# A change to a kernel

A Trainium2 kernel in Tile. Each change is traced through the code before it is run; then its result is given, and at the end why.

## The inputs

From the reference program:

~~~python
D_MODEL = 1024
BATCH = 1
SEQ = 256
DEPTH = 2
HEAD_DIM = 64
HEADS_PER_GROUP = 8
DILATION_GROUPS = ((128, 1), (512, 4), (2048, 16))
N_GROUPS = len(DILATION_GROUPS)
N_ATTN_HEADS = N_GROUPS * HEADS_PER_GROUP
QKV_WIDTH = N_ATTN_HEADS * HEAD_DIM
ATTN_OUT = HEADS_PER_GROUP * HEAD_DIM
CONV_WIDTH = D_MODEL
CONV_K = 3
D_FF = ((8 * D_MODEL // 3) + 127) // 128 * 128
IN_WIDTH = 3 * QKV_WIDTH + 3 * CONV_WIDTH + 2 * D_MODEL
NUM_BUCKETS = 32
MAX_DISTANCE = 2048
BLOCK = 128
N_SUB = 3
EPS = 1e-6
NEG_INF = -1e30
DEPTH_2 = 1
CHUNK = 64
N_HEADS = 16
N_KV_HEADS = 4
WINDOW = 128
WINDOW_CHUNKS = WINDOW // CHUNK
N_BUCKETS = 32
MAX_DISTANCE_2 = 128
LRU_WIDTH = D_MODEL
LRU_BLOCKS = 16
LRU_BLOCK = LRU_WIDTH // LRU_BLOCKS
CONV_WIDTH_2 = 4
LRU_C = 8.0
D_FF_2 = 2816
RMS_EPS = 1e-6
Q_W = N_HEADS * HEAD_DIM
KV_W = N_KV_HEADS * HEAD_DIM
IN_W = Q_W + 2 * KV_W + 2 * LRU_WIDTH
N_BRANCHES = 2
NEG_INF_2 = -1e30
_drawn_inputs = setup_inputs
def setup_inputs(seed=0):
    out = dict(first_inputs(seed))
    for name, value in second_inputs(seed + 1).items():
        if name != "x":
            out[name + "_2"] = value
    return out
def setup_inputs(seed=0):
    import zlib
    import numpy as np
    out = dict(_drawn_inputs(seed))
    spreads = {}
    factors = {'rg_a_b_2': 4.374, 'attn_sinks_2': 8.0, 'ffn2_post_g_2': 3.552}
    for name, (base, spread) in spreads.items():
        noise = np.random.default_rng([zlib.crc32(name.encode()), seed]).standard_normal(out[name].shape)
        drawn = base * np.exp(spread * noise) if base else spread * noise
        out[name] = __import__('jax').numpy.asarray(drawn.astype(out[name].dtype))
    for name, factor in factors.items():
        out[name] = (out[name] * factor).astype(out[name].dtype)
    return out
~~~

## The kernel

This version passes the check below. Parts that the changes do not touch are left out, as marked.

~~~python
from contextlib import ExitStack
import concourse.bass as bass
import concourse.tile as tile
from concourse import mybir
from concourse._compat import with_exitstack
from concourse.masks import make_identity
F32 = mybir.dt.float32
F32R = mybir.dt.float32r
AF = mybir.ActivationFunctionType
ALU = mybir.AluOpType
AX = mybir.AxisListType
D = 1024
S = 256
DFF = 2816
NF = DFF // 128
EPS = 1e-6
NEG = -1e30
NBUF_RAW = 3
NBUF_W = 5
LEAD = NBUF_W - 1
N_SPECIAL = 12
PCOL = {}
_n = 0
for _name, _w in [
    ("ada_b", 144), ("norm_g", 48), ("final_g", 8), ("conv_w", 48),
    ("pre0", 8), ("pre1", 8), ("pre2", 8), ("post0", 8), ("post1", 8), ("post2", 8),
    ("conv_w_2", 32), ("conv_b_2", 8), ("rg_a_b", 8), ("rg_x_b", 8), ("lam", 8),
    ("b_gate", 16), ("sinks", 16),
]:
    PCOL[_name] = (_n, _n + _w)
    _n += _w
NPAR = _n
TABLE = (0, 0, 1, 2, 3)
def strip_cols(g):
    return slice(256 * g, 256 * g + (256 if g < 4 else 384))
def _ffn_order(i):
    o = []
    for f in range(4 if i == 0 else 0, NF):
        o += [("g", i, f), ("u", i, f)]
    return o + [("d", i, j) for j in range(NF)]
def _mix1_order(l):
    o = [("in", l, 60 + i) for i in range(16)]
    for p in range(4):
        if p % 2 == 0:
            o += [("v", l, g, p // 2, half) for g in range(3) for half in range(2)]
        o += [("in", l, 12 + 4 * g + p) for g in range(3)]
        o += [("in", l, 4 * g + p) for g in range(3)]
    for i in range(8):
        o += [("in", l, 44 + i), ("in", l, 52 + i), ("in", l, 36 + i)]
    o += [("ao", l, i) for i in range(4)]
    o += [("co", l, i) for i in range(8)]
    o += [("wo", l, i) for i in range(8)]
    return o
MIX2_SECOND = [(w[0], int(w[1])) for w in
               "x0 g0 x1 g1 x2 x3 g2 x4 x5 g3 r0 x6 x7 g4 g5 g6 r1 g7".split()]
def _mix2_order():
    o = [("in2", 20 + i) for i in range(8)]
    for kind, i in MIX2_SECOND:
        o.append({"x": ("in2", 12 + i), "g": ("gt", 8 + i), "r": ("rg", i)}[kind])
    o += [("v2", 0), ("v2", 1), ("in2", 8), ("in2", 9)]
    o += [("in2", i) for i in range(8)] + [("gt", i) for i in range(8)]
    o += [("ao2", i) for i in range(8)]
    o += [("lo", i) for i in range(8)]
    o += [("wo2", i) for i in range(8)]
    return o
def _start_order():
    o = []
    for k in range(8):
        o += [("a", 0, 8 + k), ("a", 0, k), ("s", k)]
    return o
def weight_order():
    subs = [(l, s) for l in range(2) for s in range(3)]
    main, ends, extra, busy = [], [], [], set()
    for i, (l, s) in enumerate(subs):
        part = _mix1_order(l) if s == 1 else _ffn_order(2 * l + s // 2)
        ends.append(len(main) + len(part) - (8 if s == 1 else NF))
        busy.update(range(len(main) - 2, len(main) + 14))
        if s == 1:
            busy.update(range(ends[-1] - 9, ends[-1] + 8))
        main += part
        kinds = [(l, s, 2)]
        if i + 1 < len(subs):
            kinds += [(*subs[i + 1], 1), (*subs[i + 1], 0)]
        mods = [[("a", kl, ks * 24 + kind * 8 + j) for j in range(8)] for kl, ks, kind in kinds]
        if i == 0:
            mods = [[t for pair in zip(*mods[:2]) for t in pair], mods[2]]
        extra.append(sum(mods, []))
    at = {}
    free = range(2, ends[0] + NF - 6)
    for j, t in enumerate(extra[0]):
        at.setdefault(free[j * len(free) // len(extra[0])], []).append(t)
    free = [p for p in range(ends[0] + NF, ends[-1] - 6) if p not in busy]
    todo, credit = sum(extra[1:], []), 0.0
    for n, p in enumerate(free):
        due, rate = -(len(sum(extra[1:], [])) - len(todo)), 0.0
        for end, part in zip(ends[1:], extra[1:]):
            due += len(part)
            left = sum(1 for q in free[n:] if q < end - 6)
            if due > 0:
                rate = max(rate, due / left)
        credit += rate
        while todo and credit > 0.999:
            at.setdefault(p, []).append(todo.pop(0))
            credit -= 1.0
    assert not todo
    out = _start_order()
    for i, m in enumerate(main):
        out += [m] + at.get(i, [])
    return out + _ffn_order(4) + _mix2_order() + _ffn_order(5)
@with_exitstack
def tile_two_blocks(ctx: ExitStack, tc: tile.TileContext, wts, xT, cvec, par, tabs, onehot, smask, out):
    nc = tc.nc
    ctx.enter_context(tc.manual_schedule())
    order = weight_order()
    one = ctx.enter_context(tc.tile_pool(name="one", bufs=1))
    rawp = ctx.enter_context(tc.tile_pool(name="rawp", bufs=NBUF_RAW))
    wp = ctx.enter_context(tc.tile_pool(name="wp", bufs=NBUF_W))
    tp = ctx.enter_context(tc.tile_pool(name="tp", bufs=2))
    dramp = ctx.enter_context(tc.tile_pool(name="dramp", bufs=1, space=bass.MemoryType.DRAM))
    psp = ctx.enter_context(tc.tile_pool(name="psp", bufs=1, space=bass.MemoryType.PSUM))
    uid = [0]
    def name(s):
        uid[0] += 1
        return f"{s}_{uid[0]}"
    banks = [list(range(8)), []]
    def psum(label="x"):
        ring = banks[label == "at"]
        ring.append(ring.pop(0))
        return psp.tile([128, 512], F32, tag=f"ps{ring[-1]}", name=name(f"ps_{label}"))
    def divide_banks(n):
        every = banks[0] + banks[1]
        banks[:] = [every[:8 - n], every[8 - n:]]
    def temp(tag, cols=S, bufs=2, dt=F32):
        bufs = 9 if tag == "w" else bufs
        return tp.tile([128, cols], dt, tag=tag, name=name(tag), bufs=bufs)
    x = one.tile([128, 8, S], F32, tag="x", name="x")
    prm = one.tile([128, NPAR], F32, tag="prm", name="prm")
    cs = one.tile([128, D], F32, tag="cs", name="cs")
    modr = one.tile([128, 144], F32, tag="modr", name="modr")
    eff = one.tile([128, 144], F32, tag="eff", name="eff")
    ident = one.tile([128, 128], F32, tag="ident", name="ident")
    ones = one.tile([128, 128], F32, tag="ones", name="ones")
    epst = one.tile([128, 1], F32, tag="epst", name="epst")
    a6 = one.tile([128, 8], F32, tag="a6", name="a6")
    pg = one.tile([128, 24], F32, tag="pg", name="pg")
    spc = one.tile([128, 8], F32, tag="spc", name="spc")
    pga = one.tile([128, 16], F32, tag="pga", name="pga")
    nsink = one.tile([128, 16], F32, tag="nsink", name="nsink")
    hb = one.tile([128, 16], F32, tag="hb", name="hb")
    junk = one.tile([128, 1], F32, tag="junk", name="junk")
    U = [one.tile([128, 3 + S], F32, tag=f"U{i}", name=f"U{i}") for i in range(3)]
    strips = dramp.tile([48, 384], F32, tag="strips", name="strips")
    def P(n, i=None, w=1):
        a, b = PCOL[n]
        return prm[:, a:b] if i is None else prm[:, a + i:a + i + w]
    def blocks(t, n=S):
        return t.rearrange("p (k n) -> p k n", n=n)
    AREA = {"D0": 16, "D1": 18, "D2": 16, "D3": 13, "D4": 8, "D5": 16, "S0": 8}
    def area(tag, cols, dt=F32):
        assert cols <= AREA[tag] * S
        return one.tile([128, cols], dt, tag=tag, name=name(tag))
    V, A = nc.vector, nc.scalar
    def f32(ap):
        return ap.bitcast(F32)
    pending = []
    def later(f):
        pending.append(f)
    def slot():
        now, pending[:] = pending[:], []
        for f in now:
            f()
    def flush():
        while pending:
            slot()
    def split(hi, lo, src):
        A.activation(hi, src, AF.Copy)
        later(lambda: V.tensor_tensor(lo, src, f32(hi), op=ALU.subtract))
    class Stream:
        def __init__(self):
            self.raw, self.ready, self.free = {}, {}, []
            self.dma = self.done = self.pos = 0
            self.late = None
        def load(self):
            if 2 * self.dma < len(order):
                t = rawp.tile([128, 2048], F32, tag="raw", name=f"raw{self.dma}")
                nc.sync.dma_start(t, wts[self.dma])
                self.raw[self.dma] = t
                self.dma += 1
        def prep(self):
            i = self.done
            src = self.raw[i // 2][:, (i % 2) * 1024:(i % 2 + 1) * 1024]
            key = order[i]
            if key[0] == "a":
                col = key[1] * 72 + key[2]
                self.finish()
                V.scalar_tensor_tensor(src, src, 1.0, cs, op0=ALU.mult, op1=ALU.mult,
                                       accum_out=modr[:, col:col + 1])
                if key[1] == 0 and key[2] < 48 and key[2] // 8 != 5:
                    self.modulate(0, key[2] // 24, key[2] % 24 // 8, key[2] % 8, 1)
                elif key[2] % 8 == 7:
                    self.modulate(key[1], key[2] // 24, key[2] % 24 // 8, 0, 8)
            else:
                hi = wp.tile([128, 1024], F32R, tag="whi", name=f"whi{i}")
                lo = wp.tile([128, 1024], F32R, tag="wlo", name=f"wlo{i}")
                A.activation(hi, src, AF.Copy)
                self.ready[i] = (hi, lo)
                self.finish()
                self.late = (i, hi, lo, src)
            self.done += 1
            if i % 2 == 1 or self.done == len(order):
                self.free.append(i // 2)
            while self.free and (self.late is None or self.late[0] // 2 != self.free[0]):
                self.raw.pop(self.free.pop(0))
                self.load()
        def finish(self):
            if self.late is not None:
                _, hi, lo, src = self.late
                V.tensor_tensor(lo, src, f32(hi), op=ALU.subtract)
                self.late = None
        def modulate(self, l, sub, kind, j, w):
            c = l * 72 + sub * 24 + kind * 8 + j
            e = eff[:, c:c + w]
            V.tensor_tensor(e, modr[:, c:c + w], P("ada_b", c, w), op=ALU.add)
            if kind == 1:
                V.scalar_tensor_tensor(e, e, 1.0, P("norm_g", (l * 3 + sub) * 8 + j, w), op0=ALU.add, op1=ALU.mult)
            if kind == 2 and sub != 1:
                V.tensor_scalar(e, e, 0.5, None, op0=ALU.mult)
        def next(self, key):
            while order[self.pos][0] == "a":
                self.pos += 1
            assert order[self.pos] == key, (order[self.pos], key)
            i = self.pos
            lead = LEAD if i >= START else 0
            while self.done < len(order):
                j = self.done
                n = sum(1 for q in range(i + 1, j + 1) if order[q][0] != "a")
                if j > i and (n > lead or lead == 0):
                    break
                self.prep()
            if self.late is not None and self.late[0] == i:
                self.finish()
            self.pos += 1
            hi, lo = self.ready.pop(i)
            return hi.rearrange("p (k n) -> p k n", n=128), lo.rearrange("p (k n) -> p k n", n=128)
    START = len(_start_order())
    ws = Stream()
    hooks = []
    def run_hooks():
        if hooks:
            try:
                next(hooks[0])
            except StopIteration:
                hooks.pop(0)
    def drain_hooks():
        while hooks:
            run_hooks()
    held = {}
    def mm(key, nk, n, src, last=None):
        slot()
        xh, xl, cols = src[:3]
        ps = psum("".join(map(str, key)) + f"n{n}")
        def product(k, w, wl, xh=xh, xl=xl, cols=cols, o=0, done=True):
            a, b = ps[:, o:o + cols], ps[:, o:o + S]
            nc.tensor.matmul(a, w, xh[:, k, :cols], start=k == 0, stop=False)
            nc.tensor.matmul(b, w, xl[:, k, :S], start=False, stop=False)
            nc.tensor.matmul(a, wl, xh[:, k, :cols], start=False, stop=k == nk - 1)
        ws_, rest = [], []
        for k in range(nk):
            b = n * nk + k
            kk = key + (b // 8,)
            if b % 8 == 0 or kk not in held:
                held.clear()
                held[kk] = ws.next(kk)
            hi, lo = held[kk]
            w = hi[:, b % 8], lo[:, b % 8]
            ws_.append(w)
            if last is not None and k == nk - 1:
                rest.append(lambda: product(nk - 1, *ws_[-1]))
            else:
                product(k, *w)
        if last is not None:
            for f in last:
                f()
            if not last:
                last += rest
                run_hooks()
                return ps
            for f in rest:
                f()
        if len(src) > 3:
            if src[5] is not None:
                src[5]()
            for k in range(nk):
                product(k, *ws_[k], src[3], src[4], S, S)
        run_hooks()
        return ps
    class Norm:
        pass
    cur = Norm()
    def rstd_of(acc, tag):
        ps = psum()
        nc.tensor.matmul(ps[:, :S], ones, acc, start=True, stop=True)
        r0, v, t = temp("w"), temp("w"), temp("w")
        r = temp(tag, bufs=1)
        A.activation(r0, ps[:, :S], AF.Abs_reciprocal_sqrt, bias=epst, scale=1.0 / D)
        V.tensor_scalar(v, ps[:, :S], 1.0 / D, EPS, op0=ALU.mult, op1=ALU.add)
        V.tensor_tensor(t, r0, r0, op=ALU.mult)
        V.scalar_tensor_tensor(t, t, -0.5, v, op0=ALU.mult, op1=ALU.mult)
        V.scalar_tensor_tensor(r, t, 1.5, r0, op0=ALU.add, op1=ALU.mult)
        return r
    def preload_root():
        A.activation(junk, epst, AF.Abs_reciprocal_sqrt)
    def square_sum(acc, src, n, scale=None):
        kw = {} if scale is None else {"scale": scale}
        if n == 0:
            A.activation(acc, src, AF.Square, **kw)
            return
        sq = temp("w")
        A.activation(sq, src, AF.Square, **kw)
        later(lambda: V.tensor_tensor(acc, acc, sq, op=ALU.add))
    def enter_start(gain, shift, final=None, by_block=False):
        nonlocal cur
        cur = Norm()
        cur.gain, cur.shift, cur.final = gain, shift, final
        cur.special = 18 if by_block else N_SPECIAL
        cur.double, cur.rstd, cur.waiting = None, None, []
        cur.cols = S + 2 if shift is not None else S
        cur.acc = temp("acc", bufs=1)
        if final is not None:
            cur.acc2 = temp("acc2", bufs=1)
        cur.XH = blocks(one.tile([128, 8 * (S + 2)], F32R, tag="XH", name=name("XH")), S + 2)
        cur.XL = blocks(area("S0", 2048, F32R))
    def enter_shift(n, w):
        sh = cur.shift[:, n:n + w]
        V.tensor_copy(cur.XH[:, n:n + w, S], sh)
        V.tensor_tensor(cur.XH[:, n:n + w, S + 1], sh, f32(cur.XH[:, n:n + w, S]), op=ALU.subtract)
    def enter_block(n, sums=True):
        A.activation(cur.XH[:, n, :S], x[:, n], AF.Copy, scale=cur.gain[:, n:n + 1])
        c = cur
        later(lambda: V.scalar_tensor_tensor(c.XL[:, n], x[:, n], c.gain[:, n:n + 1], f32(c.XH[:, n, :S]),
                                             op0=ALU.mult, op1=ALU.subtract))
        if sums:
            enter_sums(n)
    def enter_sums(n):
        square_sum(cur.acc, x[:, n], n)
        if cur.final is not None:
            square_sum(cur.acc2, x[:, n], n, cur.final[:, n:n + 1])
    def bc(r, n=2):
        return r[:, None, :].to_broadcast([128, n, S])
    def norm_chain():
# ... lines 351 to 357 left out
        else:
# ... lines 359 to 363 left out
            V.tensor_tensor(a2, t, ps[:, :S], op=ALU.mult)
            r0, v, r2 = temp("w"), temp("w"), temp("w")
            A.activation(r0, a2, AF.Abs_reciprocal_sqrt, bias=epst, scale=1.0 / D)
            V.tensor_scalar(v, a2, 1.0 / D, EPS, op0=ALU.mult, op1=ALU.add)
            V.tensor_tensor(t, r0, r0, op=ALU.mult)
            V.scalar_tensor_tensor(t, t, -0.5, v, op0=ALU.mult, op1=ALU.mult)
            V.scalar_tensor_tensor(r2, t, 1.5, r0, op0=ALU.add, op1=ALU.mult)
            c.rstd = temp("rstd", bufs=1)
            V.tensor_tensor(c.rstd, r2, c.rx, op=ALU.mult)
# ... lines 373 to 375 left out
        for n in range(8):
# ... lines 377 to 383 left out
            else:
                split(c.HH[:, n], c.HL[:, n], z)
            yield
        if c.final is not None:
# ... lines 388 to 390 left out
    def when_normed(f):
        if cur.rstd is None:
            cur.waiting.append(f)
        else:
            f()
    def source(i):
        if cur.double and i < 2:
            return (*cur.double, cur.middle if i == 0 else None)
        if i < cur.special:
            return (cur.XH, cur.XL, cur.cols)
        return (cur.HH, cur.HL, S)
# ... lines 402 to 476 left out
    def ffn(i, leave):
# ... lines 478 to 481 left out
        class Act:
            def __init__(self, first):
                self.at = st[first:first + NF]
            def __getitem__(self, idx):
                t, k = self.at[idx[1]]
                return t[:, k, idx[2]] if len(idx) > 2 else t[:, k]
        AH, AL = Act(0), Act(NF)
        def evacuate(f, pgt, put):
# ... lines 490 to 493 left out
            def product():
                a = temp("w")
                if bv is None:
                    V.tensor_tensor(a, v, sl, op=ALU.mult)
                else:
                    V.scalar_tensor_tensor(a, v, bv, sl, op0=ALU.add, op1=ALU.mult)
                split(AH[:, f], AL[:, f], a)
            later(product)
        if i == 0:
# ... lines 503 to 521 left out
        def f(n, ps):
            if n == 0:
                enter_start(*nxt)
            to = temp("w") if restore else x[:, n]
            V.scalar_tensor_tensor(to, ps[:, :S], gate[:, n:n + 1], x[:, n], op0=ALU.mult, op1=ALU.add)
            if restore:
                A.activation(x[:, n].rearrange("p (t b) -> p b t", b=2), to.rearrange("p (b t) -> p b t", b=2), AF.Copy)
            enter_block(n)
            if n == 6:
                preload_root()
            if n == 7 and cur.shift is not None:
                enter_shift(0, 8)
# ... lines 534 to 536 left out
        def finish(r, after):
            for m in range(0, 8, 2):
                fm, xm = st["f"][:, m:m + 2], x[:, m:m + 2]
                V.tensor_tensor(fm, fm, bc(r), op=ALU.mult)
                V.tensor_tensor(xm, xm, fm, op=ALU.add)
                after(m)
# ... lines 543 to 546 left out
            def after(m):
                for j in range(m, m + 2):
                    A.activation(c.XH[:, j, :S], x[:, j], AF.Copy, scale=c.gain[:, j:j + 1])
                for f in held_back:
                    f()
                held_back[:] = [lambda j=j: V.scalar_tensor_tensor(
                    c.XL[:, j], x[:, j], c.gain[:, j:j + 1], f32(c.XH[:, j, :S]),
                    op0=ALU.mult, op1=ALU.subtract) for j in range(m, m + 2)]
                for j in range(m, m + 2):
                    enter_sums(j)
# ... lines 557 to 587 left out
    def softmax_rows(lg, nm, rb):
        n = len(lg)
        sm = temp("sm", 4, 3)
        for e in range(n):
            A.activation(lg[e], lg[e], AF.Exp, bias=nm[:, e:e + 1], scale=-1.0, accum_out=sm[:, e:e + 1])
        V.reciprocal(sm[:, :n], sm[:, :n])
        V.tensor_copy(rb.rearrange("p (e d) -> p e d", d=64), sm[:, :n, None].to_broadcast([128, n, 64]))
    def transposes(pairs, dst, rb=None):
        n = len(pairs)
        pairs = pairs + ([rb[:, :128], rb[:, 128:]] if rb is not None else [])
        for c in range(0, len(pairs), 4):
            part = pairs[c:c + 4]
            ps = psum("at")
# ... lines 601 to 605 left out
        if rb is not None:
            R = temp("R", S)
# ... lines 608 to 610 left out
    def finish_heads(po, R, oh, ol):
        o = temp("w")
        pv = po.rearrange("p (tb e t) -> p e tb t", tb=2, e=2)
        for e in range(2):
            h = slice(64 * e, 64 * e + 64)
            V.tensor_tensor(reverse(o[h]), pv[h, e],
                            R[h].rearrange("p (tb t) -> p tb t", tb=2), op=ALU.mult)
        later(lambda: split(oh, ol, o))
    def reverse(ap):
        return ap.rearrange("p (b t) -> p b t", b=2)[:, :, ::-1]
    def put_queries(hi, lo, y):
        h3, l3 = (a.rearrange("p (b t) -> p b t", b=2) for a in (hi, lo))
        A.activation(h3, reverse(y), AF.Copy, scale=0.125)
        later(lambda: V.scalar_tensor_tensor(l3, reverse(y), 0.125, f32(h3), op0=ALU.mult, op1=ALU.subtract))
    def project_out(key, M, leave):
        src = (M[:, 0], M[:, 1], S)
        last = []
        for i, ps in enumerate([mm(key, 8, i, src, last) for i in range(2)]):
            leave(i, ps)
        for i in range(2, 8):
            leave(i, mm(key, 8, i, src))
    def mixer1(l, leave):
        SG = area("D5", 4096).rearrange("p (j k n) -> p j k n", j=2, n=S)
# ... lines 634 to 641 left out
        hs = (cur.HH, cur.HL, S)
        r1 = area("D1", 4608, F32R)
        KP = [r1[:, j * 1536:(j + 1) * 1536].rearrange("p (g e s) -> p g e s", g=3, e=2) for j in range(2)]
        Qv = r1[:, 3072:].rearrange("p (j g s) -> p j g s", j=2, g=3)
        f2 = area("D2", 4096)
        VV = [f2[:, j * 1536:(j + 1) * 1536].rearrange("p (b g n) -> p b g n", b=2, g=3) for j in range(2)]
        f3 = area("D3", 2056)
        B = f3[:, :1032].rearrange("p (e n) -> p e n", e=2)
        PTS = f2[:, 3072:], area("D4", 1024)
        OT = area("S0", 2048, F32R).rearrange("p (j k n) -> p j k n", j=2, k=4)
# ... lines 652 to 654 left out
        def load_bias(p):
            for e in range(2):
                src = strips[2 * p + e, 0:1]
                nc.gpsimd.dma_start(B[:, e].rearrange("p (k c) -> p k c", c=129), bass.AP(
                    tensor=src.tensor, offset=src.offset, ap=[[1, 128], [8 * 384, 4], [1, 129]]))
        def bias(tb, e):
            b = B[:, e]
            kinds = b.rearrange("p (k c) -> p k c", c=129)
            near = (b[:, 1:257].rearrange("p (k c) -> p k c", c=128)[:, ::-1], kinds[:, :2, :128])[tb]
            return near, kinds[:, 2:, :128]
        def attend(p):
            flush()
            LGS = [t.rearrange("p (e n) -> p e n", e=2) for t in (temp("ht", 1024, 1), f3[:, 1032:])]
# ... lines 668 to 694 left out
            for tb in range(2):
                R = transposes([LGS[tb][:, e, c * 128:c * 128 + 128] for c in range(4) for e in range(2)],
# ... lines 697 to 708 left out
        load_bias(0)
        divide_banks(4)
        for p in range(4):
            if p % 2 == 0:
                for g in range(3):
                    direct_v([("v", l, g, p // 2, half) for half in range(2)], [VV[p // 2][:, b, g] for b in range(2)])
            for g in range(3):
                y = mm(("in", l), 8, 12 + 4 * g + p, hs)[:, :S]
                for e in range(2):
                    h = slice(64 * e, 64 * e + 64)
                    split(KP[0][h, g, e], KP[1][h, g, e], y[h])
            for g in range(3):
                y = mm(("in", l), 8, 4 * g + p, hs)[:, :S]
# ... lines 722 to 724 left out
        for i in range(8):
# ... lines 726 to 740 left out
            if i == 0:
                Z = area("D1", 4096, F32R).rearrange("p (j k n) -> p j k n", j=2, n=S)
            split(Z[:, 0, i], Z[:, 1, i], y)
        drain_hooks()
        for i in range(8):
            ps = mm(("ao", l), 4, i, (OT[:, 0], OT[:, 1], S))
            V.tensor_tensor(SG[:, 1, i], ps[:, :S], SG[:, 1, i], op=ALU.mult)
        divide_banks(0)
        M = area("D0", 4096, F32R).rearrange("p (j k n) -> p j k n", j=2, n=S)
        for i in range(8):
            ps = mm(("co", l), 8, i, (Z[:, 0], Z[:, 1], S))
            V.tensor_tensor(SG[:, 0, i], ps[:, :S], SG[:, 0, i], op=ALU.mult)
            V.tensor_tensor(SG[:, 0, i], SG[:, 0, i], SG[:, 1, i], op=ALU.add)
            split(M[:, 0, i], M[:, 1, i], SG[:, 0, i])
        project_out(("wo", l), M, leave)
    def direct_v(keys, dst):
        ps = [psum() for _ in range(2)]
        for half, key in enumerate(keys):
            slot()
            hi, lo = (w.rearrange("p k n -> p (k n)").rearrange("p (k n) -> p k n", n=256) for w in ws.next(key))
            for b in range(2):
                c = slice(b * 128, b * 128 + 128)
                for k in range(4):
                    kk = half * 4 + k
                    o = ps[b][:, :256]
                    nc.tensor.matmul(o, cur.HH[:, kk, c], hi[:, k], start=kk == 0, stop=False)
                    nc.tensor.matmul(o, cur.HL[:, kk, c], hi[:, k], start=False, stop=False)
                    nc.tensor.matmul(o, cur.HH[:, kk, c], lo[:, k], start=False, stop=kk == 7)
            run_hooks()
        A.activation(dst[0], ps[0][:, :256], AF.Copy)
        A.activation(dst[1], ps[1][:, :256], AF.Copy)
    def mixer2(leave):
        xg = area("D5", 4096)
        XCt, Gt = xg[:, :2048], xg[:, 2048:]
        XC, G = blocks(XCt), blocks(Gt)
        XCR = area("D1", 4096, F32R).rearrange("p (j k n) -> p j k n", j=2, n=S)
        hooks.append(norm_chain())
        T1 = blocks(area("D4", 2048))
        f2 = area("D2", 4096)
        Rw, Iw = f2[:, :2048], f2[:, 2048:]
        R, I = blocks(Rw), blocks(Iw)
        def recurrence_gates(j):
            flush()
            hi, lo = ws.next(("rg", j))
            out = [psum("rg") for _ in range(4)]
            for i, ps in zip(range(4 * j, 4 * j + 4), out):
                for z in range(2):
                    o, w = ps[:, z * S:(z + 1) * S], i % 4 * 2 + z
                    nc.tensor.matmul(o, hi[:, w], XCR[:, 0, i], start=True, stop=False)
                    nc.tensor.matmul(o, hi[:, w], XCR[:, 1, i], start=False, stop=False)
                    nc.tensor.matmul(o, lo[:, w], XCR[:, 0, i], start=False, stop=True)
            def evacuate():
                for i, ps in zip(range(4 * j, 4 * j + 4), out):
                    A.activation(R[:, i], ps[:, :S], AF.Sigmoid, bias=P("rg_a_b", i))
                    A.activation(I[:, i], ps[:, S:], AF.Sigmoid, bias=P("rg_x_b", i))
                    A.activation(R[:, i], R[:, i], AF.Tanh, scale=spc[:, i:i + 1])
                    yield
            return evacuate()
        def recurrence_input(i, ps, j):
            y = XC[:, i]
            u = front(ps, j)[0]
            def taps():
                A.activation(y, u, AF.Identity, scale=P("conv_w_2", 24 + i), bias=P("conv_b_2", i))
                later(lambda: tap(1))
            def tap(j):
                V.scalar_tensor_tensor(y[:, j:], u[:, :S - j], P("conv_w_2", 24 - 8 * j + i), y[:, j:],
                                       op0=ALU.mult, op1=ALU.add)
                if j < 3:
                    tap(j + 1)
                else:
                    split(XCR[:, 0, i], XCR[:, 1, i], y)
            later(taps)
        for i in range(8):
            ps = mm(("in2",), 8, 20 + i, source(i))
            when_normed(lambda ps=ps, i=i: front(ps, i, G[:, i]))
        j = 8
        for kind, i in MIX2_SECOND:
            if kind == "r":
                hooks.append(recurrence_gates(i))
                continue
            if kind == "x":
                recurrence_input(i, mm(("in2",), 8, 12 + i, source(j)), j)
            else:
                y, _ = front(mm(("gt",), 8, 8 + i, source(j)), j)
                A.activation(T1[:, i], y, AF.Tanh, bias=hb[:, 8 + i:9 + i], scale=0.5)
            j += 1
        gates = hooks.pop()
        hs = (cur.HH, cur.HL, S)
        f3 = area("D3", 3076)
        VV = f3[:, :512].rearrange("p (b n) -> p b n", b=2)
        r1 = area("D1", 3584, F32R)
        KP = r1[:, :2048].rearrange("p (j b e s) -> p j b e s", j=2, b=2, e=2)
        QR = [r1[:, 2048 + 512 * j:2560 + 512 * j].rearrange("p (j s) -> p j s", j=2) for j in range(3)]
        BI = [f3[:, 512 + 512 * j:1024 + 512 * j].rearrange("p (e s) -> p e s", e=2) for j in range(2)]
        LGS = [[[f3[:, 1536 + 129 * e:1665 + 129 * e] for e in range(2)],
                [f3[:, 1794 + 257 * e:2051 + 257 * e] for e in range(2)]],
               [[U[0][:, 129 * e:129 * e + 129] for e in range(2)], [U[1 + e][:, :257] for e in range(2)]]]
        ptz = f3[:, 2308:2820], f3[:, 2820:3076]
        OH = blocks(area("S0", 2048, F32R))
        OL = blocks(one.tile([128, 2048], F32R, tag="XH", name=name("OL")))
        nc.gpsimd.memset(f32(KP[64:128, :, :, 0]), 0.0)
        nc.gpsimd.memset(f32(KP[0:64, :, :, 1]), 0.0)
        def heads(i):
            return (i, 4 + i) if i < 4 else (4 + i, 8 + i)
        for b in BI:
            nc.gpsimd.memset(b[64:128, :, 192:256], NEG)
            nc.gpsimd.memset(b[0:64, :, 0:64], NEG)
        def load_bias(i):
            for half in range(2):
                h, c = slice(64 * half, 64 * half + 64), 64 - 64 * half
                src = strips[32 + heads(i)[0], 64:65]
                nc.gpsimd.dma_start(BI[i % 2][h, :, c:c + 192], bass.AP(
                    tensor=src.tensor, offset=src.offset, ap=[[1, 64], [4 * 384, 2], [1, 192]]))
        def load_sink(i):
            for tb in range(2):
                for e, h in enumerate(heads(i)):
                    nc.gpsimd.tensor_copy(LGS[i % 2][tb][e][:, 128 * (tb + 1):], nsink[:, h:h + 1])
        def attend(i):
            B = BI[i % 2]
            j = i // 4
            Q = QR[i % 3]
            lgs = LGS[i % 2]
            rb = temp("rb", 256)
            outs = []
            for tb in range(2):
                ns = 128 * (tb + 1)
                q = slice(tb * 128, tb * 128 + 128)
                ps = psum("at")
                o = ps[:, :2 * ns].rearrange("p (e s) -> p e s", e=2)
                ph, plo = KP[:, 0, j, :, :ns], KP[:, 1, j, :, :ns]
                nc.tensor.matmul(o, Q[:, 0, q], ph, start=True, stop=False)
                nc.tensor.matmul(o, Q[:, 1, q], ph, start=False, stop=False)
                nc.tensor.matmul(o, Q[:, 0, q], plo, start=False, stop=True)
                outs.append(o)
            yield
            mx = temp("mx", 6, 3)
            for tb in range(2):
                ns = 128 * (tb + 1)
                for e, h in enumerate(heads(i)):
                    V.tensor_tensor_reduce(lgs[tb][e][:, :ns], outs[tb][:, e], B[:, e, S - ns:], -1.0,
                                           nsink[:, h:h + 1], ALU.add, ALU.min, mx[:, 2 * tb + e:2 * tb + e + 1])
            softmax_rows([lgs[tb][e] for tb in range(2) for e in range(2)], mx[:, :4], rb)
            del ps, o, outs
            if i + 2 < 8:
                load_sink(i + 2)
                load_bias(i + 2)
            yield
            transposes([lgs[tb][e][:, :128] for tb in range(2) for e in range(2)], ptz[0])
            R = transposes([lgs[1][e][:, 128:256] for e in range(2)], ptz[1], rb)
            yield
            po = psum("at")
            vc = slice(j * 128, j * 128 + 128)
            nc.tensor.matmul(po[:, :256], VV[:, 0, vc], ptz[0][:, :256], start=True, stop=True)
            nc.tensor.matmul(po[:, 256:], VV[:, 0, vc], ptz[0][:, 256:], start=True, stop=False)
            nc.tensor.matmul(po[:, 256:], VV[:, 1, vc], ptz[1], start=False, stop=True)
            finish_heads(po, R, OH[:, i], OL[:, i])
        for i in range(2):
            load_sink(i)
            load_bias(i)
        def recurrence():
            half = [slice(m, m + 1024) for m in (0, 1024)]
            parts = [slice(m, m + 512) for m in range(0, 2048, 512)]
            yield from gates
            ds = [temp("ht", 1024, 1), one.tile([128, 1024], F32, tag="cs", name="cs2")]
            for c, d in zip(half, ds):
                V.tensor_scalar(d, Rw[:, c], -1.0, 1.0, op0=ALU.mult, op1=ALU.add)
                V.tensor_tensor(Iw[:, c], Iw[:, c], XCt[:, c], op=ALU.mult)
                A.activation(XCt[:, c], d, AF.Abs_reciprocal_sqrt)
            yield
            for c in half:
                V.tensor_tensor(XCt[:, c], XCt[:, c], XCt[:, c], op=ALU.mult)
            yield
            for m, c in enumerate(parts):
                d = ds[m // 2][:, m % 2 * 512:m % 2 * 512 + 512]
                V.tensor_tensor(d, d, XCt[:, c], op=ALU.mult)
                V.scalar_tensor_tensor(d, d, 2.0, XCt[:, c], op0=ALU.subtract, op1=ALU.mult)
                yield
                V.scalar_tensor_tensor(XCt[:, c], Rw[:, c], 2.0, d, op0=ALU.mult, op1=ALU.mult)
                V.tensor_scalar(Rw[:, c], XCt[:, c], -1.0, 1.0, op0=ALU.mult, op1=ALU.add)
                V.scalar_tensor_tensor(XCt[:, c], Rw[:, c], 1.0, XCt[:, c], op0=ALU.add, op1=ALU.mult)
                yield
            while not last_softmax:
                yield
            A.activation(XCt, XCt, AF.Sqrt)
            A.activation(Gt, Gt, AF.Gelu_apprx_tanh)
            yield
            for m, c in enumerate(parts):
                V.tensor_tensor(Iw[:, c], Iw[:, c], XCt[:, c], op=ALU.mult)
                for i in range(2 * m, 2 * m + 2):
                    b = slice(i * S, i * S + S)
                    V.tensor_tensor_scan(XCt[:, b], Rw[:, b], Iw[:, b], 0.0, op0=ALU.mult, op1=ALU.add)
                V.tensor_tensor(XCt[:, c], XCt[:, c], Gt[:, c], op=ALU.mult)
                yield
        side = recurrence()
        live, last_softmax = [], []
        def both():
            for n in range(-4, 16):
                for i in (n - 4, n - 2, n - 3, n - 2):
                    if 0 <= i < 8:
                        next(live[i], None)
                if n == 10:
                    last_softmax.append(True)
                next(side, None)
                yield
        divide_banks(5)
        hooks.append(both())
        direct_v([("v2", 0), ("v2", 1)], [VV[:, b] for b in range(2)])
        for c in range(2):
            y = mm(("in2",), 8, 8 + c, hs)[:, :S]
            for e in range(2):
                h = slice(64 * e, 64 * e + 64)
                split(KP[h, 0, c, e], KP[h, 1, c, e], y[h])
        for i in range(8):
            q = QR[i % 3]
            put_queries(q[:, 0], q[:, 1], mm(("in2",), 8, i, hs)[:, :S])
            live.append(attend(i))
        T0 = []
        for i in range(8):
            if i % 4 == 0:
                t = temp("ht", 1024, 1) if i == 0 else one.tile([128, 1024], F32, tag="cs", name="cs3")
                T0 += [t[:, j * S:j * S + S] for j in range(4)]
            ps = mm(("gt",), 8, i, hs)
            A.activation(T0[i], ps[:, :S], AF.Tanh, bias=hb[:, i:i + 1], scale=0.5)
        for _ in side:
            pass
        hooks.clear()
        Y = area("D1", 4096, F32R).rearrange("p (j k n) -> p j k n", j=2, n=S)
        for i in range(8):
            ps = mm(("ao2",), 8, i, (OH, OL, S))
            V.scalar_tensor_tensor(T1[:, i], T1[:, i], 1.0, ps[:, :S], op0=ALU.add, op1=ALU.mult)
            if i % 2 == 0:
                split(Y[:, 0, i:i + 2], Y[:, 1, i:i + 2], XC[:, i:i + 2])
        divide_banks(0)
        M = area("D0", 4096, F32R).rearrange("p (j k n) -> p j k n", j=2, n=S)
        for i in range(8):
            ps = mm(("lo",), 8, i, (Y[:, 0], Y[:, 1], S))
            V.scalar_tensor_tensor(T0[i], T0[i], 1.0, ps[:, :S], op0=ALU.add, op1=ALU.mult)
            V.tensor_tensor(T0[i], T0[i], T1[:, i], op=ALU.add)
            A.activation(M[:, 0, i], T0[i], AF.Copy, scale=0.5)
            later(lambda i=i: V.scalar_tensor_tensor(
                M[:, 1, i], T0[i], 0.5, f32(M[:, 0, i]), op0=ALU.mult, op1=ALU.subtract))
        project_out(("wo2",), M, leave)
    nc.sync.dma_start(cs, cvec.to_broadcast([128, D]))
    nc.sync.dma_start(prm, par)
    ws.load()
    nc.sync.dma_start(x, xT)
    for _ in range(NBUF_RAW - 1):
        ws.load()
    nc.gpsimd.memset(ones, 1.0)
    nc.gpsimd.memset(epst, EPS)
    A.activation(cs, cs, AF.Silu)
    make_identity(nc, ident)
    for u in U:
        nc.gpsimd.memset(u[:, :3], 0.0)
    c4 = area("D4", 1920)
    oh = c4[:, :1408]
    tb_ = c4[:, 1408:].rearrange("p (g n) -> p g n", g=4)
    d5 = area("D5", 2432)
    mk, st = d5[:8, :1024], d5[:, 1024:]
    nc.gpsimd.dma_start(oh, onehot)
    nc.gpsimd.dma_start(tb_, tabs)
    nc.gpsimd.dma_start(mk, smask)
    def col(l, s, kind):
        c = l * 72 + s * 24 + kind * 8
        return eff[:, c:c + 8]
    subs = [(l, s) for l in range(2) for s in range(3)]
    entries = [(col(l, s, 1), col(l, s, 0)) for l, s in subs]
    entries += [(a6, None, P("final_g")), (P("pre1"), None), (P("pre2"), None), None]
    enter_start(*entries[0], by_block=True)
    for i, (l, s) in enumerate(subs):
        lv = leave_first(col(l, s, 2), entries[i + 1], i == len(subs) - 1)
        if s == 1:
            mixer1(l, lv)
        else:
            ffn(2 * l + s // 2, lv)
    ffn(4, leave_second(pg[:, 0:8], entries[7], pga[:, 0:8], "D0"))
    mixer2(leave_second(pg[:, 8:16], entries[8], pga[:, 8:16], "D1"))
    ffn(5, leave_second(pg[:, 16:24], None))
def _bucket_first(dist):
    import numpy as np
    d = np.maximum(dist, 1).astype(np.float32)
    large = 16 + (np.log(d / 16) / np.log(2048 / 16) * 16).astype(np.int32)
    return np.where(dist < 16, dist, np.minimum(large, 31)).astype(np.int32)
def _bucket_second(rel):
    import numpy as np
    n = np.abs(rel)
    large = 7 + sum((n >= t).astype(np.int32) for t in (8, 12, 16, 23, 32, 46, 64, 91))
    return np.where(rel > 0, 16, 0) + np.where(n < 8, n, large)
def _strips():
    import numpy as np
    onehot = np.zeros((128, 1408), np.float32)
    smask = np.zeros((8, 1024), np.float32)
    i = np.arange(256)
    for g, (odd, window, dil) in enumerate(((1, 128, 1), (0, 128, 1), (0, 512, 4), (0, 2048, 16))):
        dist, c = 2 * (127 - i) + odd, strip_cols(g)
        ok = (dist >= 0) & (dist <= window) & (dist % dil == 0)
        onehot[:, c][_bucket_first(np.maximum(dist, 0)), i] = 1.0
        smask[:, c][:, ~ok] = NEG
    i = np.arange(384)
    onehot[:, strip_cols(4)][_bucket_second(i - 255), i] = 1.0
    return onehot, smask
def pack(inp):
    import numpy as np
    order = weight_order()
    wts = np.zeros(((len(order) + 1) // 2, 128, 2, 1024), np.float32)
    f = {k: np.asarray(v) for k, v in inp.items()}
    hp = []
    for i in range(8):
        hp += [i, 4 + i] if i < 4 else [4 + i, 8 + i]
    rows = np.concatenate([np.arange(64) + 64 * h for h in hp])
    in2 = f["w_in_2"][0]
    in2 = np.concatenate([in2[:, :1024][:, rows], in2[:, 1024:]], axis=1)
    mats = {}
    for l in range(2):
        for s in range(2):
            i = 2 * l + s
            mats["g", i], mats["u", i], mats["d", i] = (f[n][l, s] for n in ("ffn_w_gate", "ffn_w_up", "ffn_w_down"))
        mats["in", l], mats["co", l], mats["ao", l], mats["wo", l] = (
            f[n][l] for n in ("w_in", "w_conv_out", "w_attn_out", "w_o"))
    for j in range(2):
        i = 4 + j
        mats["g", i], mats["u", i], mats["d", i] = (f[f"ffn{j + 1}_w{n}_2"][0] for n in (1, 3, 2))
    mats["in2",] = in2
    mats["gt",], mats["lo",], mats["wo2",] = f["w_gate_2"][0], f["w_lru_out_2"][0], f["w_o_2"][0]
    mats["ao2",] = f["w_attn_out_2"][0][rows]
    for t, key in enumerate(order):
        dst = wts[t // 2, :, t % 2]
        kind = key[0]
        if kind == "a":
            _, l, j = key
            dst[:] = f["ada_w"][l][:, j * 128:(j + 1) * 128].T
        elif kind == "s":
            k = slice(key[1] * 128, key[1] * 128 + 128)
            for q in range(8):
                dst[:, q * 128:(q + 1) * 128] = mats["gu"[q % 2], 0][k, q // 2 * 128:q // 2 * 128 + 128]
        elif kind in ("v", "v2"):
            if kind == "v":
                _, l, g, p, half = key
                w, c = f["w_in"][l], (24 + 4 * g + 2 * p) * 128
            else:
                w, c, half = in2, 1280, key[1]
            dst.reshape(128, 4, 256)[:] = w[half * 512:(half + 1) * 512, c:c + 256].reshape(4, 128, 256).transpose(1, 0, 2)
        elif kind == "rg":
            d4 = dst.reshape(128, 4, 2, 128)
            for q in range(4):
                i = key[1] * 4 + q
                for z, n in enumerate(("rg_a_w_2", "rg_x_w_2")):
                    for e in range(2):
                        d4[64 * e:64 * e + 64, q, z, 64 * e:64 * e + 64] = f[n][0, 2 * i + e]
        else:
            w, j = mats[key[:-1]], key[-1]
            nk = w.shape[0] // 128
            d3 = dst.reshape(128, 8, 128)
            if nk == 8:
                d3[:] = w[:, j * 128:(j + 1) * 128].reshape(8, 128, 128).transpose(1, 0, 2)
            else:
                for q in range(8):
                    n, k = divmod(j * 8 + q, nk)
                    d3[:, q] = w[k * 128:(k + 1) * 128, n * 128:(n + 1) * 128]
    par = np.zeros((128, NPAR), np.float32)
    def put(name, v):
        a, b = PCOL[name]
        par[:, a:b] = v.reshape(-1, 128).T
    for n in ("ada_b", "norm_g", "final_g", "conv_w", "conv_w_2", "conv_b_2"):
        put(n, f[n])
    put("rg_a_b", f["rg_a_b_2"])
    put("rg_x_b", f["rg_x_b_2"])
    put("lam", f["lru_lambda_2"])
    put("b_gate", f["b_gate_2"])
    for j, n in enumerate(("ffn1", "mix", "ffn2")):
        put(f"pre{j}", f[f"{n}_pre_g_2"])
        put(f"post{j}", f[f"{n}_post_g_2"])
    a, b = PCOL["sinks"]
    par[:, a:b] = f["attn_sinks_2"]
    tabs = np.zeros((128, 4, 128), np.float32)
    for g in range(3):
        tabs[:32, g, :8] = f["rel_bias"][:, g * 8:(g + 1) * 8]
    tabs[:32, 3, :16] = f["rel_bias_2"]
    onehot, smask = _strips()
    x = np.concatenate([f["x"][0, 0::2], f["x"][0, 1::2]])
    xT = np.ascontiguousarray(x.T.reshape(8, 128, S).transpose(1, 0, 2))
    return [wts.reshape(-1, 128, 2048), xT, np.ascontiguousarray(f["c"]), par, tabs, onehot, smask]
def kernel(**inputs):
    import numpy as np
    import concourse.bacc as bacc
    from concourse.bass_utils import run_bass_kernel_spmd
    packed = pack(inputs)
    names = ["wts", "xT", "cvec", "par", "tabs", "onehot", "smask"]
    nc = bacc.Bacc("TRN2", target_bir_lowering=False, num_devices=1)
    args = [nc.dram_tensor(n, a.shape, F32, kind="ExternalInput").ap() for n, a in zip(names, packed)]
    args.append(nc.dram_tensor("out", (128, 8, S), F32, kind="ExternalOutput").ap())
    with tile.TileContext(nc) as tc:
        tile_two_blocks(tc, *args)
# ... lines 1134 to 1137 left out
~~~

## The check

Each version is built for the chip and then run in the instruction-level simulator with its race detector on. The run must end, and the outputs must be finite and agree with the reference within bounds. A version can fail by a data race, a semaphore race, a deadlock, NaN or inf, wrong values, a read of memory that it has not written, or a refusal by the build. The simulator fills memory that was never written with NaN and refuses most reads of bytes that still belong to an earlier tile. Tile gives a tile its slot at its first write; tiles of one tag take their slots in the order in which the code first writes them, while other ready work may be reordered; a deadlock over slots is found when the kernel is built.

## Change 1, to the kernel above

~~~diff
--- before.py
+++ after.py
@@ -52,7 +52,7 @@
     o += [("wo", l, i) for i in range(8)]
     return o
 MIX2_SECOND = [(w[0], int(w[1])) for w in
-               "x0 g0 x1 g1 x2 x3 g2 x4 x5 g3 r0 x6 x7 g4 g5 g6 r1 g7".split()]
+               "x0 g0 x1 x2 x3 g1 x4 x5 g2 r0 g3 x6 x7 g4 g5 r1 g6 g7".split()]
 def _mix2_order():
     o = [("in2", 20 + i) for i in range(8)]
     for kind, i in MIX2_SECOND:
@@ -128,8 +128,9 @@
         ring.append(ring.pop(0))
         return psp.tile([128, 512], F32, tag=f"ps{ring[-1]}", name=name(f"ps_{label}"))
     def divide_banks(n):
-        every = banks[0] + banks[1]
-        banks[:] = [every[:8 - n], every[8 - n:]]
+        work, own = banks
+        k = n - len(own)
+        banks[:] = [work[:-k], own + work[-k:]] if k > 0 else [own[:-k] + work, own[-k:]]
     def temp(tag, cols=S, bufs=2, dt=F32):
         bufs = 9 if tag == "w" else bufs
         return tp.tile([128, cols], dt, tag=tag, name=name(tag), bufs=bufs)
@@ -940,6 +941,7 @@
                         next(live[i], None)
                 if n == 10:
                     last_softmax.append(True)
+                    divide_banks(3)
                 next(side, None)
                 yield
         divide_banks(5)
~~~

### Trace

1. The hunks.
   - `MIX2_SECOND`: reorders the second phase of `mixer2` and, through `_mix2_order`, the weight stream. `r0` moves one product earlier and `r1` stands before `g6 g7`.
   - `divide_banks`: changes which list order the eight `ps` tags take between `banks[0]` (work) and `banks[1]` ("at").
   - `both`: adds `divide_banks(3)` at n == 10, giving back two "at" banks.

2. Is the stream still consistent? `weight_order` and the loop in `mixer2` read the same list, and `pack` fills by `order`. x0..x7, g0..g7, r0 and r1 each appear once, 18 entries. The assert in `next` therefore holds.

3. Are the inputs of the gates written? r0 reads `XCR[:, :, 0..3]`; x0..x3 precede it. r1 reads 4..7, after x7. `recurrence_gates` starts with `flush()`, which runs taps, `tap(1)` and the split, nested ones included. Closed.

4. Can `next(hooks[0])` meet the wrong generator? After r0 come g3 x6 x7 g4 g5: four evacuations, then StopIteration on the fifth. So r1 finds the r0 generator gone, provided `norm_chain` ended before r0. Seventeen products precede r0, and `source` reads HH from index `cur.special`; its eight HH yields must lie before that. `norm_chain` is partly left out, but this entry has no final gain. `hooks.pop()` then returns r1's generator, with two steps taken by g6 and g7.

5. Banks around r0. Four tiles a,b,c,d take the newest positions. g3, x6, x7 and g4 take the other four while a..d are evacuated; g5 reuses a, read after g3. No tile is rewritten before its reader in issue order. Three x in a row (x1 x2 x3) hold `u` for about two slots, against eight banks or nine `w` temporaries; `front` is left out, but its hold is per product. Nothing collides there.

6. Banks at `divide_banks(5)`. The last eight allocations are g4,g5,ra,rb,rc,rd,g6,g7. With own empty, k=5: work=[g4,g5,ra], own=[rb,rc,rd,g6,g7]. Is ra drained? Yes, by the hook in g6; rb by g7. rc and rd are drained by `side` at n=-4 and -3, and the first `psum("at")` comes at n=2. `direct_v` takes the g4 and g5 banks, whose readers are issued.

7. `side` now runs one step earlier: gates end at n=-2 with `ds`, squares at n=-1, parts at n=0..7, idle at 8 and 9, Sqrt at 10, parts at 11..14. `temp("ht", 1024, 1)` is rewritten by `T0[0]` after the n=8 hook; `ds[0]` was read last by n=3. "cs3" is first written after n=12, and `ds[1]` ends at n=7. XC is complete before n=-2 through r1's flush.

8. The arithmetic of `divide_banks`. 8/0 to 4: work 4, own 4. To 0: k=-4, `own[:4] + work` and `own[4:]` empty. k=0 gives `own[:0] + work` and own intact. The mixer2 path: 5 to 3, k=-2, work=own[:2]+3 banks =5, own=3; then 0: k=-3, 8 and 0. No tag is lost or doubled, and `psum` looks up `banks` at each call.

9. Are the two returned banks free at n=10? At n=9 the order is po5, logits 7a and 7b, then transposes 6t1, 6t2: five. At n=10 po6 takes po5's bank, 7t1 and 7t2 take 7a's and 7b's after softmax 7 at n=9. The ring is [6t1,6t2,po6,7t1,7t2]; returned are the 6t1 and 6t2 banks. The evacuating lines of `transposes` are left out, but even a deferred copy would run in `slot()` at the next product, ahead of its `psum`. gt 3 takes 6t1's bank.

10. The remaining "at" use is po7 at n=11, in po6's bank, read directly by `finish_heads` at n=10. The Trainium skill's PSUM page forbids two engines in one bank × quadrant at once; Tile orders same-bank accesses within a tile, and successive tiles of one tag through the slot's release. No tile changes tag, since the tag is fixed at `psum()`. `has_written` is also safe: each product's first matmul has `start` true.

11. mixer1: at `divide_banks(0)`, `drain_hooks()` has finished attention, so own banks placed first are the older ones. At `divide_banks(4)` the four newest still become own.

12. Weighing: no operand, shape or space total changes. The riskiest new access is gt 3's product into 6t1's bank, closed by 6's transposes ending at n=9; next is ra in the work ring, closed by g6's `run_hooks`. The residue is in left-out lines of `front` and `norm_chain`. The forecast is a pass.

Verdict before the run: it passes the check (chance of passing: 90 in 100).

### Result

The version passed the check.

## Why change 1 passed

A near version deadlocked:

~~~text
DeadlockException: Deadlock detected!
Tile ps_x_1344_20229 (needed by I-20237, InstMatmult from kernel.py::767) is waiting for a slot of tag 'ps0' of pool 'psp' (bufs=1); all of that tag's slots are held by ps_rg_1337_20114.
Tile whi697_20264 (needed by I-20266, InstActivation from kernel.py::206) is waiting for a slot of tag 'whi' of pool 'wp' (bufs=5); all of that tag's slots are held by whi692_20075, whi693_20107, whi694_20140, whi695_20175, whi696_20231.
Tile raw351_20302 (needed by I-20303, InstDMACopy from kernel.py::187) is waiting for a slot of tag 'raw' of pool 'rawp' (bufs=3); all of that tag's slots are held by raw348_20079, raw349_20144, raw350_20235.
[cut]
~~~

From that version to this one:

~~~diff
--- before.py
+++ after.py
@@ -131,5 +131,5 @@
         work, own = banks
         k = n - len(own)
-        banks[:] = [work[k:], own + work[:k]] if k > 0 else [own[:-k] + work, own[-k:]]
+        banks[:] = [work[:-k], own + work[-k:]] if k > 0 else [own[:-k] + work, own[-k:]]
     def temp(tag, cols=S, bufs=2, dt=F32):
         bufs = 9 if tag == "w" else bufs
~~~

The easiest place to break is `divide_banks(5)` in `mixer2`. The last eight `psum` calls are g4, g5, the four tiles of r1 (ra to rd), g6 and g7. The products of g6 and g7 run the r1 hook once each, so only ra and rb have their readers written. rc and rd wait for the `run_hooks()` inside `direct_v`.

`work[:-k]` leaves work = [g4, g5, ra] and `own + work[-k:]` puts rc and rd among the "at" banks. `direct_v` calls `psum()` twice and gets the g4 and g5 banks, already read. The first "at" tile comes at n = 2, after `side` has read rc and rd at n = -4 and -3.

The near version had `work[k:]`, so work was [rd, g6, g7]. The first `direct_v` tile then took rd's bank before the hook that reads rd. The message agrees: `ps_x_1344` waits for `ps0`, held by `ps_rg_1337`, which is likely rd, since the message does not say which gate tile it is. The waits on `whi` and `raw` likely follow from that one.

The deciding rule comes from code and message: with `bufs=1` per `ps` tag and each engine's order fixed by `manual_schedule`, a tile's readers must be written before the next tile of that tag is first written, if they would otherwise stand on their engine behind work that waits for that write, as the `whi` activation does here. The later `divide_banks(3)` returns the banks of 6t1 and 6t2, whose transposes were run at n = 9.

On a chip. No chip run of this version is shown, and a pass in the simulator leaves that open.

The trace in hindsight. The forecast was right. Step 6 decided it: it listed the last eight tiles, split them 3 and 5, and asked for each gate tile when it is drained. That is the point where the near version deadlocked. Recounted, its split and the n = -4 and -3 reads hold, as do the 17 products of step 4, the schedule of step 7 and the five-tile ring of step 9. Step 12 ranked gt 3's bank first, while the near run shows the slice direction at `divide_banks(5)` to be the tighter place. Steps 4, 5, 9 and 11 lean on left-out lines of `norm_chain`, `front`, `transposes` and `mixer1`; the pass settles those doubts for the simulator only.

To carry over. When a change reorders or splits a ring of single-buffer PSUM tags, list the tiles oldest to newest at the split and check that each bank's readers are written before the next `psum()` that takes it, above all where a hook still holds unread tiles.
